# A change to a kernel

A Trainium2 kernel in Tile. Each change is traced through the code before it is run; then its result is given, and at the end why.

## The inputs

From the reference program:

~~~python
D_MODEL = 2048
BATCH = 1
SEQ = 256
DEPTH = 1
N_META = 16
CHUNK = 64
MIX_WIDTH = D_MODEL
GLA_WIDTH = MIX_WIDTH // 2
POOL_WIDTH = MIX_WIDTH - GLA_WIDTH
GLA_HEADS = 4
GLA_DV = GLA_WIDTH // GLA_HEADS
GLA_DK = GLA_DV // 2
GLA_KW = GLA_HEADS * GLA_DK
GATE_RANK = 16
GATE_TAU = 16.0
POOL_WINDOWS = (2, 4, 8, 16)
POOL_GROUPS = len(POOL_WINDOWS)
POOL_GC = POOL_WIDTH // POOL_GROUPS
D_FF = 4 * D_MODEL
EPS = 1e-6
SPLIT_POINTS = (
    GLA_KW,
    2 * GLA_KW,
    2 * GLA_KW + GLA_WIDTH,
    2 * GLA_KW + 2 * GLA_WIDTH,
    2 * GLA_KW + 2 * GLA_WIDTH + GATE_RANK,
)
D_IN = 2 * GLA_KW + 2 * GLA_WIDTH + GATE_RANK + POOL_WIDTH
kernel_name = "hybrid_gla_multiscale_pool_meta"
_drawn_inputs = setup_inputs
def setup_inputs(seed: int = 0) -> dict:
    key = jax.random.key(seed)
    ks = jax.random.split(key, 16)
    f32 = jnp.float32
    nrm = lambda k, shape, s: jax.random.normal(k, shape, f32) * s
    return {
        "x": nrm(ks[0], (BATCH, SEQ, D_MODEL), 1.0),
        "meta_tokens": nrm(ks[1], (N_META, D_MODEL), 1.0),
        "norm1_w": 1.0 + nrm(ks[2], (DEPTH, D_MODEL), 0.02),
        "w_in": nrm(ks[3], (DEPTH, D_MODEL, D_IN), D_MODEL ** -0.5),
        "gate_w2": nrm(ks[4], (DEPTH, GATE_RANK, GLA_KW), GATE_RANK ** -0.5),
        "gate_b": nrm(ks[5], (DEPTH, GLA_KW), 0.1),
        "gla_norm_w": 1.0 + nrm(ks[6], (DEPTH, GLA_DV), 0.02),
        "pool_w": nrm(ks[7], (DEPTH, POOL_GROUPS, POOL_GC, POOL_GC), POOL_GC ** -0.5),
        "pool_scale": 1.0 + nrm(ks[8], (DEPTH, POOL_WIDTH), 0.1),
        "w_out": nrm(ks[9], (DEPTH, MIX_WIDTH, D_MODEL), MIX_WIDTH ** -0.5),
        "norm2_w": 1.0 + nrm(ks[10], (DEPTH, D_MODEL), 0.02),
        "mlp_w1": nrm(ks[11], (DEPTH, D_MODEL, D_FF), D_MODEL ** -0.5),
        "mlp_w2": nrm(ks[12], (DEPTH, D_FF, D_MODEL), D_FF ** -0.5),
        "final_norm_w": 1.0 + nrm(ks[13], (D_MODEL,), 0.02),
    }
def setup_inputs(seed=0):
    import zlib
    import numpy as np
    out = dict(_drawn_inputs(seed))
    spreads = {}
    factors = {'norm1_w': 3.012,
     'gate_b': 3.486,
     'gla_norm_w': 20.308,
     'norm2_w': 10.806,
     'final_norm_w': 21.343,
     'pool_scale': 3.202}
    for name, (base, spread) in spreads.items():
        noise = np.random.default_rng([zlib.crc32(name.encode()), seed]).standard_normal(out[name].shape)
        drawn = base * np.exp(spread * noise) if base else spread * noise
        out[name] = __import__('jax').numpy.asarray(drawn.astype(out[name].dtype))
    for name, factor in factors.items():
        out[name] = (out[name] * factor).astype(out[name].dtype)
    return out
~~~

## The kernel

This version passes the check below.

~~~python
from contextlib import ExitStack
import concourse.bass as bass
import concourse.tile as tile
from concourse import mybir
from concourse._compat import with_exitstack
F32 = mybir.dt.float32
F32R = mybir.dt.float32r
I32 = mybir.dt.int32
AF = mybir.ActivationFunctionType
ALU = mybir.AluOpType
PSUM = bass.MemoryType.PSUM
P = 128
D = 2048
KD = D // P
S = 256
NT = S // P
META = 16
L = META + S
H = 4
DK = 128
DV = 256
RANK = 16
FF = 4 * D
GROUPS = 8
EPS = 1e-6
MAGIC = 0x5F3759DF
C_ID, C_TRI, C_AFT, C_ONE, C_MASK, C_MAFT = 0, 128, 256, 384, 512, 640
N_CONST = 656
@with_exitstack
def hybrid_gla_pool_kernel(
    ctx: ExitStack,
    tc: tile.TileContext,
    wts: bass.AP,
    xT: bass.AP,
    x: bass.AP,
    meta: bass.AP,
    w_glr: bass.AP,
    gate_w2: bass.AP,
    rows: bass.AP,
    cols: bass.AP,
    pool_w: bass.AP,
    const: bass.AP,
    out: bass.AP,
):
    nc = tc.nc
    act, dve, pe = nc.scalar, nc.vector, nc.tensor
    cp = ctx.enter_context(tc.tile_pool(name="cp", bufs=1))
    big = ctx.enter_context(tc.tile_pool(name="big", bufs=1))
    mp = ctx.enter_context(tc.tile_pool(name="mp", bufs=4))
    rawp = ctx.enter_context(tc.tile_pool(name="rawp", bufs=3))
    hip = ctx.enter_context(tc.tile_pool(name="hip", bufs=4))
    lop = ctx.enter_context(tc.tile_pool(name="lop", bufs=4))
    accp = ctx.enter_context(tc.tile_pool(name="accp", bufs=4, space=PSUM))
    gpp = ctx.enter_context(tc.tile_pool(name="gpp", bufs=4, space=PSUM))
    gstack = ctx.enter_context(ExitStack())
    gq = gstack.enter_context(tc.tile_pool(name="gq", bufs=1))
    gt = gstack.enter_context(tc.tile_pool(name="gt", bufs=4))
    def acc():
        return accp.tile([P, 512], F32, tag="acc", name="acc")
    def gp():
        return gpp.tile([P, 512], F32, tag="gp", name="gp")
    def split(raw, hi, lo):
        act.copy(out=hi, in_=raw)
        dve.tensor_tensor(out=lo, in0=raw, in1=hi.bitcast(F32), op=ALU.subtract)
    def raw_chunk(ci, parts=1):
        raw = rawp.tile([P, 2048], F32, tag="raw", name="raw")
        n = 2048 // parts
        for i in range(parts):
            nc.sync.dma_start(out=raw[:, i * n : (i + 1) * n], in_=wts[ci, :, i * n : (i + 1) * n])
        return raw
    def halves(raw):
        res = []
        for hf in range(2):
            hi = hip.tile([P, 1024], F32R, tag="hi", name="hi")
            lo = lop.tile([P, 1024], F32R, tag="lo", name="lo")
            split(raw[:, hf * 1024 : (hf + 1) * 1024], hi, lo)
            res.append((hi, lo))
        return res
    cst = cp.tile([P, N_CONST], F32, name="cst")
    ident = cst[:, C_ID : C_ID + P]
    col = cp.tile([P, 40], F32, name="col")
    n1, n2, psc = col[:, 0:16], col[:, 16:32], col[:, 32:40]
    nc.gpsimd.dma_start(out=col, in_=cols)
    u_hi = big.tile([P, KD, L], F32R, tag="u_hi", name="u_hi")
    u_lo = big.tile([P, KD, L], F32R, tag="u_lo", name="u_lo")
    def load_xT(i):
        st = mp.tile([P, 4, L], F32, tag="m", name="xTs")
        nc.sync.dma_start(out=st, in_=xT[:, 4 * i : 4 * i + 4, :])
        return st
    def make_u(i, st):
        for j in range(4):
            k = 4 * i + j
            act.activation(u_hi[:, k, :], st[:, j, :], AF.Copy, scale=n1[:, k : k + 1])
            dve.scalar_tensor_tensor(
                out=u_lo[:, k, :], in0=st[:, j, :], scalar=n1[:, k : k + 1],
                in1=u_hi[:, k, :].bitcast(F32), op0=ALU.mult, op1=ALU.subtract,
            )
    raw0 = rawp.tile([P, 2048], F32, tag="raw", name="raw")
    xs = [load_xT(0)]
    nc.sync.dma_start(out=raw0[:, 0:1024], in_=wts[0, :, 0:1024])
    xs.append(load_xT(1))
    nc.sync.dma_start(out=raw0[:, 1024:2048], in_=wts[0, :, 1024:2048])
    xs.append(load_xT(2))
    raw1 = raw_chunk(1)
    xs.append(load_xT(3))
    nc.gpsimd.dma_start(out=cst, in_=const)
    glr_raw = gq.tile([P, KD * RANK], F32, name="glr_raw")
    nc.gpsimd.dma_start(out=glr_raw, in_=w_glr)
    g2 = gq.tile([48, 512], F32, name="g2")
    nc.gpsimd.dma_start(out=g2, in_=gate_w2)
    gb = gq.tile([P, 512], F32, name="gb")
    nc.gpsimd.dma_start(out=gb, in_=rows[:, 0:512].partition_broadcast(P))
    gnw = gq.tile([P, DV], F32, name="gnw")
    nc.gpsimd.dma_start(out=gnw, in_=rows[:, 512:768].partition_broadcast(P))
    def rsqrt(dst, ssq, n, parts, w):
        v = cp.tile([P, w], F32, tag="rs_v", name="rs_v", bufs=2)[:parts]
        a = cp.tile([P, w], F32, tag="rs_a", name="rs_a", bufs=2)[:parts]
        dve.tensor_scalar(out=v, in0=ssq, scalar1=1.0 / n, scalar2=EPS, op0=ALU.mult, op1=ALU.add)
        dve.tensor_scalar(
            out=a.bitcast(I32), in0=v.bitcast(I32), scalar1=1, scalar2=None,
            op0=ALU.logical_shift_right,
        )
        dve.tensor_scalar(
            out=dst.bitcast(I32), in0=a.bitcast(I32), scalar1=-1, scalar2=MAGIC,
            op0=ALU.mult, op1=ALU.add,
        )
        for _ in range(3):
            dve.tensor_tensor(out=a, in0=v, in1=dst, op=ALU.mult)
            dve.scalar_tensor_tensor(out=a, in0=a, scalar=-0.5, in1=dst, op0=ALU.mult, op1=ALU.mult)
            dve.scalar_tensor_tensor(out=dst, in0=a, scalar=1.5, in1=dst, op0=ALU.add, op1=ALU.mult)
    ssq1 = cp.tile([P, 3], F32, name="ssq1")
    rstd = cp.tile([P, 3], F32, name="rstd")
    rbc = cp.tile([P, L], F32, name="rbc")
    def rms1():
        dve.memset(ssq1, 1.0)
        for t in range(3):
            n = P if t < 2 else META
            xn = mp.tile([P, D], F32, tag="m", name="xn")
            nc.sync.dma_start(out=xn[:n], in_=x[:, t, :] if t < 2 else meta)
            act.activation(xn[:n], xn[:n], AF.Square, accum_out=ssq1[:n, t : t + 1])
        rsqrt(rstd, ssq1, D, P, 3)
        ps = gp()
        for t in range(3):
            n = P if t < 2 else META
            o = META + t * P if t < 2 else 0
            dg = gt.tile([P, P], F32, tag="sm", name="dg")
            dve.tensor_scalar(
                out=dg[:n, :n], in0=ident[:n, :n], scalar1=rstd[:n, t : t + 1], scalar2=None, op0=ALU.mult
            )
            pe.matmul(ps[:, o : o + n], cst[:n, C_ONE : C_ONE + P], dg[:n, :n], start=True, stop=True)
        dve.tensor_copy(out=rbc, in_=ps[:, :L])
    def ws_strip(raws, lo_t, side=None):
        n = L - lo_t
        ps = [acc(), acc()]
        for c, raw in enumerate(raws):
            if callable(raw):
                raw = raw()
            for hf, (hi, lo) in enumerate(halves(raw)):
                for j in range(4):
                    k = c * 8 + hf * 4 + j
                    for m in range(2):
                        o = ps[m][:, :n]
                        cs = slice(j * 256 + m * P, j * 256 + (m + 1) * P)
                        pe.matmul(o, hi[:, cs], u_hi[:, k, lo_t:L], start=k == 0, stop=False)
                        pe.matmul(o, hi[:, cs], u_lo[:, k, lo_t:L], start=False, stop=False)
                        pe.matmul(o, lo[:, cs], u_hi[:, k, lo_t:L], start=False, stop=k == KD - 1)
            run_side()
        return [p[:, :n] for p in ps]
    def as_chunk(ps, ci, a_hi, a_lo, off, ks, k0, first, last):
        hs = halves(raw_chunk(ci))
        for j in range(4):
            hi, lo = hs[j // 2]
            cs = slice((j % 2) * 512, (j % 2 + 1) * 512)
            k = k0 + j
            for t in range(NT):
                ts = slice(off + t * P, off + (t + 1) * P)
                st, sp = first and j == 0, last and j == 3
                pe.matmul(ps[t], a_hi[:, k, ts], hi[:, cs], start=st, stop=False)
                pe.matmul(ps[t], a_hi[:, k, ts], lo[:, cs], start=False, stop=False)
                pe.matmul(ps[t], a_lo[:, k, ts], hi[:, cs], start=False, stop=sp)
        run_side()
    side = []
    def run_side(n=2):
        for _ in range(min(n, len(side))):
            side.pop(0)()
    make_u(0, xs[0])
    pend = [1, 2, 3]
    ps_first = [acc(), acc()]
    for c, raw in enumerate((raw0, raw1)):
        for hf in range(2):
            hi = hip.tile([P, 1024], F32R, tag="hi", name="hi")
            lo = lop.tile([P, 1024], F32R, tag="lo", name="lo")
            split(raw[:, hf * 1024 : (hf + 1) * 1024], hi, lo)
            if pend:
                i = pend.pop(0)
                make_u(i, xs[i])
            for j in range(4):
                k = c * 8 + hf * 4 + j
                for m in range(2):
                    o = ps_first[m][:, :L]
                    cs = slice(j * 256 + m * P, j * 256 + (m + 1) * P)
                    pe.matmul(o, hi[:, cs], u_hi[:, k, :], start=k == 0, stop=False)
                    pe.matmul(o, hi[:, cs], u_lo[:, k, :], start=False, stop=False)
                    pe.matmul(o, lo[:, cs], u_hi[:, k, :], start=False, stop=k == KD - 1)
    ci = 2
    kp = [p[:, :L] for p in ps_first]
    rms1()
    kT = [gq.tile([P, L], F32, name=f"kT{h}") for h in range(H)]
    def evac_k(h, p):
        dve.tensor_tensor(out=kT[h], in0=p, in1=rbc, op=ALU.mult)
    evac_k(0, kp[0])
    evac_k(1, kp[1])
    def ws_next(lo_t=0):
        nonlocal ci
        a, b = ci, ci + 1
        ci += 2
        return ws_strip([lambda: raw_chunk(a), lambda: raw_chunk(b)], lo_t)
    kp = ws_next()
    evac_k(2, kp[0])
    evac_k(3, kp[1])
    gl = gq.tile([P, KD, 48], F32R, name="gl")
    glr_v = glr_raw.rearrange("p (k c) -> p k c", c=RANK)
    dve.memset(gl.bitcast(F32), 0.0)
    act.copy(out=gl[:, :, 0:16], in_=glr_v)
    dve.tensor_tensor(
        out=gl[:, :, 32:48], in0=glr_v, in1=gl[:, :, 0:16].bitcast(F32), op=ALU.subtract
    )
    ps = acc()
    for k in range(KD):
        pe.matmul(ps[:48, :L], gl[:, k, :], u_hi[:, k, :], start=k == 0, stop=False)
        pe.matmul(ps[:48, :L], gl[:, k, :], u_lo[:, k, :], start=False, stop=k == KD - 1)
    glrT = gq.tile([48, L], F32, name="glrT")
    act.copy(out=glrT, in_=ps[:48, :L])
    lg = [gq.tile([P if t < 2 else META, 512], F32, name=f"lg{t}") for t in range(3)]
    def log_gate(t):
        n = P if t < 2 else META
        o = META + t * P if t < 2 else 0
        ps = gp()
        pe.matmul(ps[:n], glrT[:, o : o + n], g2, start=True, stop=True)
        g = gt.tile([P, 544], F32, tag="tmp", name="g")[:n, :512]
        dve.scalar_tensor_tensor(
            out=g, in0=ps[:n], scalar=rstd[:n, t : t + 1], in1=gb[:n], op0=ALU.mult, op1=ALU.add
        )
        a = gt.tile([P, 544], F32, tag="tmp", name="a")[:n, :512]
        act.activation(a, g, AF.Abs)
        act.activation(a, a, AF.Exp, scale=-1.0)
        act.activation(a, a, AF.Ln, bias=1.0)
        dve.scalar_tensor_tensor(out=lg[t], in0=g, scalar=0.0, in1=a, op0=ALU.min, op1=ALU.subtract)
    eG = [gq.tile([P, S], F32, name=f"eG{h}") for h in range(H)]
    ki = [gq.tile([P, S], F32, name=f"ki{h}") for h in range(H)]
    ke = [gq.tile([P, L], F32, name=f"ke{h}") for h in range(H)]
    ken = [gq.tile([P, 3 * DK], F32, name=f"ken{h}") for h in range(H)]
    def gates(h):
        hs = slice(h * DK, (h + 1) * DK)
        for t in range(2):
            ps = gp()
            pe.matmul(ps[:, :256], lg[t][:, hs], cst[:, C_TRI : C_TRI + 256], start=True, stop=True)
            ts, us = slice(t * P, (t + 1) * P), slice(META + t * P, META + (t + 1) * P)
            act.activation(eG[h][:, ts], ps[:, 0:128], AF.Exp)
            act.activation(ki[h][:, ts], ps[:, 0:128], AF.Exp, scale=-1.0)
            act.activation(ke[h][:, us], ps[:, 128:256], AF.Exp)
        ps = gp()
        pe.matmul(
            ps[:, :META], lg[2][:, hs], cst[:META, C_MAFT : C_MAFT + META], start=True, stop=True
        )
        act.activation(ke[h][:, :META], ps[:, :META], AF.Exp)
        dve.tensor_tensor(out=ki[h], in0=kT[h][:, META:], in1=ki[h], op=ALU.mult)
        dve.tensor_tensor(out=ke[h], in0=kT[h], in1=ke[h], op=ALU.mult)
    def k_natural(h):
        ps = gp()
        for t in range(2):
            pe.transpose(ps[:, t * P : (t + 1) * P], ke[h][:, META + t * P : META + (t + 1) * P], ident)
        pe.transpose(ps[:META, 2 * P : 3 * P], ke[h][:, :META], ident)
        act.copy(out=ken[h][:, : 2 * P], in_=ps[:, : 2 * P])
        act.copy(out=ken[h][:META, 2 * P : 3 * P], in_=ps[:META, 2 * P : 3 * P])
    for t in (2, 0, 1):
        side.append(lambda t=t: log_gate(t))
    for h in range(H):
        side.append(lambda h=h: gates(h))
    for h in range(H):
        side.append(lambda h=h: k_natural(h))
    vn = [gq.tile([P if t < 2 else META, H * DV], F32, name=f"vn{t}") for t in range(3)]
    def values(i, p):
        vT = gt.tile([P, 544], F32, tag="tmp", name="vT")
        for m in range(2):
            act.copy(out=vT[:, m * L : (m + 1) * L], in_=p[m])
        def back():
            for t in range(3):
                n = P if t < 2 else META
                o = META + t * P if t < 2 else 0
                ps = gp()
                for m in range(2):
                    pe.transpose(ps[:n, m * P : (m + 1) * P], vT[:, m * L + o : m * L + o + n], ident)
                act.activation(
                    vn[t][:, i * 256 : (i + 1) * 256], ps[:n, :256], AF.Copy, scale=rstd[:n, t : t + 1]
                )
        side.insert(0, back)
    for i in range(4):
        values(i, ws_next())
    qd = [gq.tile([P, S], F32, name=f"qd{h}") for h in range(H)]
    st_tiles = [mp.tile([P, 2, 4, DV], F32, tag="m", name=f"st{i}") for i in range(2)]
    st = [st_tiles[h // 2][:, h % 2] for h in range(H)]
    sc = [gq.tile([P, S], F32, name=f"sc{h}") for h in range(H)]
    gw = [gq.tile([P, H * DV], F32, name=f"gw{t}") for t in range(2)]
    ssqo = cp.tile([P, 2 * H], F32, name="ssqo")
    rso = cp.tile([P, 2 * H], F32, name="rso")
    def evac_q(h, p):
        dve.tensor_tensor(out=qd[h], in0=p, in1=rbc[:, META:], op=ALU.mult)
        dve.scalar_tensor_tensor(
            out=qd[h], in0=qd[h], scalar=float(DK) ** -0.5, in1=eG[h], op0=ALU.mult, op1=ALU.mult
        )
    def states(h):
        vs = slice(h * DV, (h + 1) * DV)
        ps = gp()
        pe.matmul(ps[:, :DV], ken[h][:META, 2 * P : 3 * P], vn[2][:, vs], start=True, stop=True)
        act.copy(out=st[h][:, 0], in_=ps[:, :DV])
        for c in range(3):
            t, r = c // 2, slice((c % 2) * 64, (c % 2) * 64 + 64)
            ps = gp()
            pe.matmul(ps[:, :DV], ken[h][r, t * P : (t + 1) * P], vn[t][r, vs], start=True, stop=True)
            dve.scalar_tensor_tensor(
                out=st[h][:, c + 1], in0=st[h][:, c], scalar=eG[h][:, c * 64 + 63 : c * 64 + 64],
                in1=ps[:, :DV], op0=ALU.mult, op1=ALU.add,
            )
    def scores(h):
        ps = gp()
        dve.memset(sc[h], 0.0)
        for t in range(2):
            ts = slice(t * P, (t + 1) * P)
            pe.matmul(ps[:, ts], ki[h][:, ts], qd[h][:, ts], start=True, stop=True)
        for t in range(2):
            ts = slice(t * P, (t + 1) * P)
            dve.copy_predicated(
                out=sc[h][:, ts], mask=cst[:, C_MASK : C_MASK + P].bitcast(I32), data=ps[:, ts]
            )
    def output(h, t):
        vs = slice(h * DV, (h + 1) * DV)
        ts = slice(t * P, (t + 1) * P)
        ps = gp()
        pe.matmul(ps[:, :DV], sc[h][:, ts], vn[t][:, vs], start=True, stop=False)
        for c in range(2):
            cs = slice(t * P + c * 64, t * P + c * 64 + 64)
            pe.matmul(
                ps[c * 64 : c * 64 + 64, :DV], qd[h][:, cs], st[h][:, 2 * t + c], start=False, stop=True
            )
        i = t * H + h
        junk = gt.tile([P, 544], F32, tag="tmp", name="junk")[:, :DV]
        act.activation(junk, ps[:, :DV], AF.Square, accum_out=ssqo[:, i : i + 1])
        dve.tensor_tensor(out=gw[t][:, vs], in0=ps[:, :DV], in1=gw[t][:, vs], op=ALU.mult)
    def evac_r(s, ps):
        for t in range(2):
            g = gw[t][:, s * 512 : (s + 1) * 512]
            act.activation(g, ps[t], AF.Silu, scale=rstd[:, t : t + 1])
            for h in range(2):
                dve.tensor_tensor(
                    out=g[:, h * DV : (h + 1) * DV], in0=g[:, h * DV : (h + 1) * DV], in1=gnw, op=ALU.mult
                )
    for i in range(2):
        p = ws_next(META)
        for m in range(2):
            evac_q(2 * i + m, p[m])
            side.append(lambda h=2 * i + m: states(h))
            side.append(lambda h=2 * i + m: scores(h))
    def evac_hl(hi, lo, ps):
        act.copy(out=hi, in_=ps)
        dve.tensor_tensor(out=lo, in0=ps, in1=hi.bitcast(F32), op=ALU.subtract)
    for s in range(2):
        rp = [acc(), acc()]
        for c in range(4):
            as_chunk(rp, ci, u_hi, u_lo, META, 4, 4 * c, c == 0, c == 3)
            ci += 1
        evac_r(s, rp)
        for h in (2 * s, 2 * s + 1):
            for t in range(2):
                side.append(lambda h=h, t=t: output(h, t))
    mg = []
    def gla_norm(t):
        rsqrt(rso[:, t * H : (t + 1) * H], ssqo[:, t * H : (t + 1) * H], DV, P, H)
        for h in range(H):
            vs = slice(h * DV, (h + 1) * DV)
            dve.tensor_scalar(
                out=gw[t][:, vs], in0=gw[t][:, vs], scalar1=rso[:, t * H + h : t * H + h + 1],
                scalar2=None, op0=ALU.mult,
            )
    def gla_T(t, b):
        if not mg:
            mg.append(mp.tile([P, 8, S], F32R, tag="m", name="mg_hi"))
            mg.append(mp.tile([P, 8, S], F32R, tag="m", name="mg_lo"))
        ps = gp()
        for j in range(4):
            k = b * 4 + j
            pe.transpose(ps[:, j * P : (j + 1) * P], gw[t][:, k * P : (k + 1) * P], ident)
        pv = ps.rearrange("p (j c) -> p j c", c=P)
        ts = slice(t * P, (t + 1) * P)
        evac_hl(mg[0][:, 4 * b : 4 * b + 4, ts], mg[1][:, 4 * b : 4 * b + 4, ts], pv)
    for t in range(2):
        side.append(lambda t=t: gla_norm(t))
    for t in range(2):
        for b in range(2):
            side.append(lambda t=t, b=b: gla_T(t, b))
    mo = []
    def pooling(g, p):
        pu = gt.tile([P, 2, L], F32, tag="tmp", name="pu")
        for m in range(2):
            dve.tensor_tensor(out=pu[:, m], in0=p[m], in1=rbc, op=ALU.mult)
        pw = gt.tile([P, 2, 256], F32, tag="pw", name="pw", bufs=2)
        nc.gpsimd.dma_start(out=pw, in_=pool_w[:, g])
        def rest():
            cur, lo = pu, 0
            for i in range(g + 1):
                w = 1 << i
                nxt = gt.tile([P, 2, L], F32, tag="tmp", name="win")
                lo += w
                dve.tensor_tensor(
                    out=nxt[:, :, lo:], in0=cur[:, :, lo:], in1=cur[:, :, lo - w : L - w], op=ALU.add
                )
                cur = nxt
            y = gt.tile([P, 2, L], F32, tag="tmp", name="y")
            dve.scalar_tensor_tensor(
                out=y[:, :, META:], in0=cur[:, :, META:], scalar=1.0 / (2 << g), in1=pu[:, :, META:],
                op0=ALU.mult, op1=ALU.subtract,
            )
            if not mo:
                mo.append(mp.tile([P, 8, S], F32R, tag="m", name="mo_hi"))
                mo.append(mp.tile([P, 8, S], F32R, tag="m", name="mo_lo"))
            for m in range(2):
                ps = gp()
                for k in range(2):
                    pe.matmul(
                        ps[:, :S], pw[:, k, m * P : (m + 1) * P], y[:, k, META:], start=k == 0, stop=k == 1
                    )
                c = 2 * g + m
                act.activation(mo[0][:, c], ps[:, :S], AF.Copy, scale=psc[:, c : c + 1])
                dve.scalar_tensor_tensor(
                    out=mo[1][:, c], in0=ps[:, :S], scalar=psc[:, c : c + 1],
                    in1=mo[0][:, c].bitcast(F32), op0=ALU.mult, op1=ALU.subtract,
                )
        return rest
    for g in range(4):
        p = ws_next()
        r = pooling(g, p)
        if g < 3:
            side.append(r)
        else:
            while side:
                side.pop(0)()
            r()
    gstack.close()
    lp = ctx.enter_context(tc.tile_pool(name="lp", bufs=1))
    zt = ctx.enter_context(tc.tile_pool(name="zt", bufs=3))
    h = lp.tile([P, NT, D], F32, name="h")
    for t in range(NT):
        nc.sync.dma_start(out=h[:, t, :], in_=x[:, t, :])
    fw = lp.tile([P, D], F32, name="fw")
    nc.gpsimd.dma_start(out=fw, in_=rows[:, 768 : 768 + D].partition_broadcast(P))
    ssq2 = cp.tile([P, NT, 4], F32, name="ssq2")
    rs2 = cp.tile([P, NT], F32, name="rs2")
    tot = cp.tile([P, NT], F32, name="tot")
    ssq3 = cp.tile([P, NT, 4], F32, name="ssq3")
    rs3 = cp.tile([P, NT], F32, name="rs3")
    u2_hi = big.tile([P, KD, S], F32R, tag="u_hi", name="u2_hi")
    u2_lo = big.tile([P, KD, S], F32R, tag="u_lo", name="u2_lo")
    def add_h(ps, s, ssq):
        for t in range(NT):
            hs = h[:, t, s * 512 : (s + 1) * 512]
            dve.tensor_tensor(out=hs, in0=ps[t], in1=hs, op=ALU.add)
            if ssq is not None:
                junk = zt.tile([P, 512], F32, tag="r", name="junk2")
                act.activation(junk, hs, AF.Square, accum_out=ssq[:, t, s : s + 1])
    def make_u2(s):
        for t in range(NT):
            ps = gp()
            for j in range(4):
                k = 4 * s + j
                pe.transpose(ps[:, j * P : (j + 1) * P], h[:, t, k * P : (k + 1) * P], ident)
            ts = slice(t * P, (t + 1) * P)
            for j in range(4):
                k = 4 * s + j
                pj = ps[:, j * P : (j + 1) * P]
                act.activation(u2_hi[:, k, ts], pj, AF.Copy, scale=n2[:, k : k + 1])
                dve.scalar_tensor_tensor(
                    out=u2_lo[:, k, ts], in0=pj, scalar=n2[:, k : k + 1],
                    in1=u2_hi[:, k, ts].bitcast(F32), op0=ALU.mult, op1=ALU.subtract,
                )
    wo = {}
    for src, s in (("g", 0), ("g", 1), ("o", 0), ("o", 1), ("g", 2), ("o", 2), ("g", 3), ("o", 3)):
        if src == "g":
            wo[s] = [acc(), acc()]
        a = mg if src == "g" else mo
        for c in range(2):
            as_chunk(wo[s], ci, a[0], a[1], 0, 4, 4 * c, src == "g" and c == 0, src == "o" and c == 1)
            ci += 1
        if src == "o":
            add_h(wo[s], s, ssq2)
            make_u2(s)
    for t in range(NT):
        dve.tensor_reduce(out=tot[:, t : t + 1], in_=ssq2[:, t, :], axis=mybir.AxisListType.X, op=ALU.add)
    rsqrt(rs2, tot, D, P, NT)
    dve.tensor_tensor(out=rs2, in0=rs2, in1=rs2, op=ALU.mult)
    rz = {}
    def mlp1(g):
        nonlocal ci
        z_hi = mp.tile([P, 8, S], F32R, tag="m", name="z_hi")
        z_lo = mp.tile([P, 8, S], F32R, tag="m", name="z_lo")
        rz[g] = (z_hi, z_lo)
        for s in range(2):
            ps = [acc(), acc()]
            for c in range(4):
                as_chunk(ps, ci, u2_hi, u2_lo, 0, 4, 4 * c, c == 0, c == 3)
                ci += 1
            for t in range(NT):
                r = zt.tile([P, 512], F32, tag="r", name="r")
                act.activation(r, ps[t], AF.Relu, scale=rs2[:, t : t + 1])
                q = zt.tile([P, 512], F32, tag="q", name="q")
                dve.scalar_tensor_tensor(
                    out=q, in0=ps[t], scalar=0.0, in1=r, op0=ALU.max, op1=ALU.mult
                )
                pt = gp()
                for j in range(4):
                    pe.transpose(pt[:, j * P : (j + 1) * P], q[:, j * P : (j + 1) * P], ident)
                pv = pt.rearrange("p (j c) -> p j c", c=P)
                ts = slice(t * P, (t + 1) * P)
                evac_hl(z_hi[:, 4 * s : 4 * s + 4, ts], z_lo[:, 4 * s : 4 * s + 4, ts], pv)
    def mlp2(g):
        nonlocal ci
        z_hi, z_lo = rz.pop(g)
        for s in range(4):
            ps = [acc(), acc()]
            for c in range(2):
                as_chunk(ps, ci, z_hi, z_lo, 0, 4, 4 * c, c == 0, c == 1)
                ci += 1
            add_h(ps, s, ssq3 if g == GROUPS - 1 else None)
    mlp1(0)
    for g in range(1, GROUPS):
        mlp1(g)
        mlp2(g - 1)
    mlp2(GROUPS - 1)
    for t in range(NT):
        dve.tensor_reduce(out=tot[:, t : t + 1], in_=ssq3[:, t, :], axis=mybir.AxisListType.X, op=ALU.add)
    rsqrt(rs3, tot, D, P, NT)
    for t in range(NT):
        for s in range(2):
            hs = h[:, t, s * 1024 : (s + 1) * 1024]
            dve.scalar_tensor_tensor(
                out=hs, in0=hs, scalar=rs3[:, t : t + 1], in1=fw[:, s * 1024 : (s + 1) * 1024],
                op0=ALU.mult, op1=ALU.mult,
            )
            nc.sync.dma_start(out=out[t * P : (t + 1) * P, s * 1024 : (s + 1) * 1024], in_=hs)
def _weights(np, w_in, w_out, w1, w2):
    def ws(a):
        n = a.shape[1] // 256
        b = a.reshape(2, 8, P, n, 256).transpose(3, 0, 2, 1, 4)
        return b.reshape(n * 2, P, 2048)
    def st(a):
        c, n = a.shape[0] // 512, a.shape[1] // 512
        b = a.reshape(c, 4, P, n, 512).transpose(3, 0, 2, 1, 4)
        return b.reshape(n, c, P, 2048)
    parts = [ws(w_in[:, 512:2048]), ws(w_in[:, 0:512])]
    parts.append(st(w_in[:, 2048:3072]).reshape(-1, P, 2048))
    parts.append(ws(w_in[:, 3088:4112]))
    o = st(w_out)
    for s, half in ((0, 0), (1, 0), (0, 1), (1, 1), (2, 0), (2, 1), (3, 0), (3, 1)):
        parts.append(o[s, 2 * half : 2 * half + 2])
    a, b = st(w1), st(w2)
    def m1(g):
        parts.append(a[2 * g : 2 * g + 2].reshape(-1, P, 2048))
    def m2(g):
        parts.append(b[:, 2 * g : 2 * g + 2].reshape(-1, P, 2048))
    m1(0)
    for g in range(1, GROUPS):
        m1(g)
        m2(g - 1)
    m2(GROUPS - 1)
    return np.concatenate(parts, axis=0)
def _constants(np):
    c = np.zeros((P, N_CONST), np.float32)
    i = np.arange(P)
    same = (i[:, None] // 64) == (i[None, :] // 64)
    upto = same & (i[:, None] <= i[None, :])
    c[:, C_ID : C_ID + P] = np.eye(P)
    c[:, C_TRI : C_TRI + P] = upto / 16.0
    c[:, C_AFT : C_AFT + P] = (same & (i[:, None] > i[None, :])) / 16.0
    c[:, C_ONE : C_ONE + P] = 1.0
    c[:, C_MASK : C_MASK + P] = upto
    j = np.arange(META)
    c[:META, C_MAFT : C_MAFT + META] = (j[:, None] > j[None, :]) / 16.0
    return c
def kernel(**inputs):
    import numpy as np
    import concourse.bacc as bacc
    from concourse.bass_utils import run_bass_kernel_spmd
    f = {n: np.asarray(a) for n, a in inputs.items()}
    x, meta = f["x"][0], f["meta_tokens"]
    w_in = f["w_in"][0]
    seq = np.concatenate([meta, x], axis=0)
    g2 = np.zeros((48, 512), np.float32)
    g2[0:16] = f["gate_w2"][0]
    g2[32:48] = f["gate_w2"][0]
    arrays = {
        "wts": _weights(np, w_in, f["w_out"][0], f["mlp_w1"][0], f["mlp_w2"][0]),
        "xT": seq.T.reshape(KD, P, L).transpose(1, 0, 2),
        "x": x.reshape(NT, P, D).transpose(1, 0, 2),
        "meta": meta,
        "w_glr": w_in[:, 3072:3088].reshape(KD, P, RANK).transpose(1, 0, 2).reshape(P, KD * RANK),
        "gate_w2": g2,
        "rows": np.concatenate([f["gate_b"][0], f["gla_norm_w"][0], f["final_norm_w"]])[None, :],
        "cols": np.concatenate(
            [f["norm1_w"][0].reshape(KD, P).T, f["norm2_w"][0].reshape(KD, P).T,
             f["pool_scale"][0].reshape(8, P).T], axis=1),
        "pool_w": f["pool_w"][0].reshape(4, 2, P, 256).transpose(2, 0, 1, 3),
        "const": _constants(np),
    }
    arrays = {f"in_{n}": np.ascontiguousarray(a) for n, a in arrays.items()}
    nc = bacc.Bacc("TRN2", target_bir_lowering=False, num_devices=1)
    args = [
        nc.dram_tensor(n, a.shape, mybir.dt.from_np(a.dtype), kind="ExternalInput").ap()
        for n, a in arrays.items()
    ]
    args.append(nc.dram_tensor("out_0", (S, D), F32, kind="ExternalOutput").ap())
    with tile.TileContext(nc) as tc:
        hybrid_gla_pool_kernel(tc, *args)
    r = run_bass_kernel_spmd(nc, [arrays], core_ids=[0])
    return np.asarray(r.results[0]["out_0"]).reshape(1, S, D)
~~~

## The check

Each version is built for the chip and then run in the instruction-level simulator with its race detector on. The run must end, and the outputs must be finite and agree with the reference within bounds. A version can fail by a data race, a semaphore race, a deadlock, NaN or inf, wrong values, a read of memory that it has not written, or a refusal by the build. The simulator fills memory that was never written with NaN and refuses most reads of bytes that still belong to an earlier tile. Tile gives a tile its slot at its first write; tiles of one tag take their slots in the order in which the code first writes them, while other ready work may be reordered; a deadlock over slots is found when the kernel is built.

## Change 1, to the kernel above

~~~diff
--- before.py
+++ after.py
@@ -62,6 +62,10 @@
     def split(raw, hi, lo):
         act.copy(out=hi, in_=raw)
         dve.tensor_tensor(out=lo, in0=raw, in1=hi.bitcast(F32), op=ALU.subtract)
+    side = []
+    def run_side(n=1):
+        for _ in range(min(n, len(side))):
+            side.pop(0)()
     def raw_chunk(ci, parts=1):
         raw = rawp.tile([P, 2048], F32, tag="raw", name="raw")
         n = 2048 // parts
@@ -78,40 +82,29 @@
         return res
     cst = cp.tile([P, N_CONST], F32, name="cst")
     ident = cst[:, C_ID : C_ID + P]
-    col = cp.tile([P, 40], F32, name="col")
-    n1, n2, psc = col[:, 0:16], col[:, 16:32], col[:, 32:40]
-    nc.gpsimd.dma_start(out=col, in_=cols)
+    col = cp.tile([P, 24], F32, name="col")
+    n2, psc = col[:, 0:16], col[:, 16:24]
+    one = cp.tile([P, 1], F32, name="one")
+    dve.memset(one, 1.0)
+    warm = cp.tile([P, 1], F32, name="warm")
+    act.activation(warm, one, AF.Ln)
     u_hi = big.tile([P, KD, L], F32R, tag="u_hi", name="u_hi")
     u_lo = big.tile([P, KD, L], F32R, tag="u_lo", name="u_lo")
-    def load_xT(i):
-        st = mp.tile([P, 4, L], F32, tag="m", name="xTs")
-        nc.sync.dma_start(out=st, in_=xT[:, 4 * i : 4 * i + 4, :])
+    def load_x(k0, n):
+        st = mp.tile([P, 4, L + 1], F32, tag="m", name="xTs")
+        nc.sync.dma_start(out=st[:, :n], in_=xT[:, k0 : k0 + n, :])
         return st
-    def make_u(i, st):
-        for j in range(4):
-            k = 4 * i + j
-            act.activation(u_hi[:, k, :], st[:, j, :], AF.Copy, scale=n1[:, k : k + 1])
-            dve.scalar_tensor_tensor(
-                out=u_lo[:, k, :], in0=st[:, j, :], scalar=n1[:, k : k + 1],
-                in1=u_hi[:, k, :].bitcast(F32), op0=ALU.mult, op1=ALU.subtract,
-            )
-    raw0 = rawp.tile([P, 2048], F32, tag="raw", name="raw")
-    xs = [load_xT(0)]
-    nc.sync.dma_start(out=raw0[:, 0:1024], in_=wts[0, :, 0:1024])
-    xs.append(load_xT(1))
-    nc.sync.dma_start(out=raw0[:, 1024:2048], in_=wts[0, :, 1024:2048])
-    xs.append(load_xT(2))
-    raw1 = raw_chunk(1)
-    xs.append(load_xT(3))
-    nc.gpsimd.dma_start(out=cst, in_=const)
+    def make_u(k, st):
+        w = st[:, L : L + 1]
+        act.activation(u_hi[:, k, :], st[:, :L], AF.Copy, scale=w)
+        dve.scalar_tensor_tensor(
+            out=u_lo[:, k, :], in0=st[:, :L], scalar=w,
+            in1=u_hi[:, k, :].bitcast(F32), op0=ALU.mult, op1=ALU.subtract,
+        )
     glr_raw = gq.tile([P, KD * RANK], F32, name="glr_raw")
-    nc.gpsimd.dma_start(out=glr_raw, in_=w_glr)
     g2 = gq.tile([48, 512], F32, name="g2")
-    nc.gpsimd.dma_start(out=g2, in_=gate_w2)
     gb = gq.tile([P, 512], F32, name="gb")
-    nc.gpsimd.dma_start(out=gb, in_=rows[:, 0:512].partition_broadcast(P))
     gnw = gq.tile([P, DV], F32, name="gnw")
-    nc.gpsimd.dma_start(out=gnw, in_=rows[:, 512:768].partition_broadcast(P))
     def rsqrt(dst, ssq, n, parts, w):
         v = cp.tile([P, w], F32, tag="rs_v", name="rs_v", bufs=2)[:parts]
         a = cp.tile([P, w], F32, tag="rs_a", name="rs_a", bufs=2)[:parts]
@@ -179,45 +172,63 @@
                 pe.matmul(ps[t], a_hi[:, k, ts], lo[:, cs], start=False, stop=False)
                 pe.matmul(ps[t], a_lo[:, k, ts], hi[:, cs], start=False, stop=sp)
         run_side()
-    side = []
-    def run_side(n=2):
-        for _ in range(min(n, len(side))):
-            side.pop(0)()
-    make_u(0, xs[0])
-    pend = [1, 2, 3]
-    ps_first = [acc(), acc()]
-    for c, raw in enumerate((raw0, raw1)):
+    kp = [acc() for _ in range(H)]
+    for c in range(4):
+        raw = rawp.tile([P, 2048], F32, tag="raw", name="raw")
+        xs = {}
+        if c == 0:
+            steps = ((0, 1), (1, 1), (2, 2))
+        else:
+            steps = ((0, 4),)
+        for o, n in steps:
+            st = load_x(4 * c + o, n)
+            for j in range(n):
+                xs[o + j] = st[:, j]
+            nc.sync.dma_start(
+                out=raw[:, o * 512 : (o + n) * 512], in_=wts[c, :, o * 512 : (o + n) * 512]
+            )
+        w = []
         for hf in range(2):
             hi = hip.tile([P, 1024], F32R, tag="hi", name="hi")
             lo = lop.tile([P, 1024], F32R, tag="lo", name="lo")
-            split(raw[:, hf * 1024 : (hf + 1) * 1024], hi, lo)
-            if pend:
-                i = pend.pop(0)
-                make_u(i, xs[i])
-            for j in range(4):
-                k = c * 8 + hf * 4 + j
-                for m in range(2):
-                    o = ps_first[m][:, :L]
-                    cs = slice(j * 256 + m * P, j * 256 + (m + 1) * P)
+            for j in (2 * hf, 2 * hf + 1):
+                make_u(4 * c + j, xs[j])
+                cs = slice((j % 2) * 512, (j % 2 + 1) * 512)
+                split(raw[:, j * 512 : (j + 1) * 512], hi[:, cs], lo[:, cs])
+            w.append((hi, lo))
+        for jj in ((0,), (1,), (2, 3)) if c == 0 else ((0, 1), (2, 3)) if c < 3 else ((0, 1, 2, 3),):
+            for m in range(H):
+                for j in jj:
+                    k = 4 * c + j
+                    hi, lo = w[j // 2]
+                    o = kp[m][:, :L]
+                    cs = slice((j % 2) * 512 + m * P, (j % 2) * 512 + (m + 1) * P)
                     pe.matmul(o, hi[:, cs], u_hi[:, k, :], start=k == 0, stop=False)
                     pe.matmul(o, hi[:, cs], u_lo[:, k, :], start=False, stop=False)
                     pe.matmul(o, lo[:, cs], u_hi[:, k, :], start=False, stop=k == KD - 1)
-    ci = 2
-    kp = [p[:, :L] for p in ps_first]
-    rms1()
+    ci = 4
+    nc.gpsimd.dma_start(out=col, in_=cols)
+    nc.gpsimd.dma_start(out=glr_raw, in_=w_glr)
+    nc.gpsimd.dma_start(out=cst, in_=const)
+    nc.gpsimd.dma_start(out=g2, in_=gate_w2)
+    nc.gpsimd.dma_start(out=gb, in_=rows[:, 0:512].partition_broadcast(P))
+    nc.gpsimd.dma_start(out=gnw, in_=rows[:, 512:768].partition_broadcast(P))
     kT = [gq.tile([P, L], F32, name=f"kT{h}") for h in range(H)]
-    def evac_k(h, p):
-        dve.tensor_tensor(out=kT[h], in0=p, in1=rbc, op=ALU.mult)
-    evac_k(0, kp[0])
-    evac_k(1, kp[1])
+    for m in range(H):
+        if m % 2:
+            dve.tensor_copy(out=kT[m], in_=kp[m][:, :L])
+        else:
+            act.copy(out=kT[m], in_=kp[m][:, :L])
+    def norm_k():
+        for m in range(H):
+            dve.tensor_tensor(out=kT[m], in0=kT[m], in1=rbc, op=ALU.mult)
+    side.append(rms1)
+    side.append(norm_k)
     def ws_next(lo_t=0):
         nonlocal ci
         a, b = ci, ci + 1
         ci += 2
         return ws_strip([lambda: raw_chunk(a), lambda: raw_chunk(b)], lo_t)
-    kp = ws_next()
-    evac_k(2, kp[0])
-    evac_k(3, kp[1])
     gl = gq.tile([P, KD, 48], F32R, name="gl")
     glr_v = glr_raw.rearrange("p (k c) -> p k c", c=RANK)
     dve.memset(gl.bitcast(F32), 0.0)
@@ -467,21 +478,20 @@
             if ssq is not None:
                 junk = zt.tile([P, 512], F32, tag="r", name="junk2")
                 act.activation(junk, hs, AF.Square, accum_out=ssq[:, t, s : s + 1])
-    def make_u2(s):
-        for t in range(NT):
-            ps = gp()
-            for j in range(4):
-                k = 4 * s + j
-                pe.transpose(ps[:, j * P : (j + 1) * P], h[:, t, k * P : (k + 1) * P], ident)
-            ts = slice(t * P, (t + 1) * P)
-            for j in range(4):
-                k = 4 * s + j
-                pj = ps[:, j * P : (j + 1) * P]
-                act.activation(u2_hi[:, k, ts], pj, AF.Copy, scale=n2[:, k : k + 1])
-                dve.scalar_tensor_tensor(
-                    out=u2_lo[:, k, ts], in0=pj, scalar=n2[:, k : k + 1],
-                    in1=u2_hi[:, k, ts].bitcast(F32), op0=ALU.mult, op1=ALU.subtract,
-                )
+    def make_u2(s, t):
+        ps = gp()
+        for j in range(4):
+            k = 4 * s + j
+            pe.transpose(ps[:, j * P : (j + 1) * P], h[:, t, k * P : (k + 1) * P], ident)
+        ts = slice(t * P, (t + 1) * P)
+        for j in range(4):
+            k = 4 * s + j
+            pj = ps[:, j * P : (j + 1) * P]
+            act.activation(u2_hi[:, k, ts], pj, AF.Copy, scale=n2[:, k : k + 1])
+            dve.scalar_tensor_tensor(
+                out=u2_lo[:, k, ts], in0=pj, scalar=n2[:, k : k + 1],
+                in1=u2_hi[:, k, ts].bitcast(F32), op0=ALU.mult, op1=ALU.subtract,
+            )
     wo = {}
     for src, s in (("g", 0), ("g", 1), ("o", 0), ("o", 1), ("g", 2), ("o", 2), ("g", 3), ("o", 3)):
         if src == "g":
@@ -492,7 +502,8 @@
             ci += 1
         if src == "o":
             add_h(wo[s], s, ssq2)
-            make_u2(s)
+            for t in range(NT):
+                side.append(lambda s=s, t=t: make_u2(s, t))
     for t in range(NT):
         dve.tensor_reduce(out=tot[:, t : t + 1], in_=ssq2[:, t, :], axis=mybir.AxisListType.X, op=ALU.add)
     rsqrt(rs2, tot, D, P, NT)
@@ -515,12 +526,14 @@
                 dve.scalar_tensor_tensor(
                     out=q, in0=ps[t], scalar=0.0, in1=r, op0=ALU.max, op1=ALU.mult
                 )
-                pt = gp()
-                for j in range(4):
-                    pe.transpose(pt[:, j * P : (j + 1) * P], q[:, j * P : (j + 1) * P], ident)
-                pv = pt.rearrange("p (j c) -> p j c", c=P)
-                ts = slice(t * P, (t + 1) * P)
-                evac_hl(z_hi[:, 4 * s : 4 * s + 4, ts], z_lo[:, 4 * s : 4 * s + 4, ts], pv)
+                def turn(s=s, t=t, q=q):
+                    pt = gp()
+                    for j in range(4):
+                        pe.transpose(pt[:, j * P : (j + 1) * P], q[:, j * P : (j + 1) * P], ident)
+                    pv = pt.rearrange("p (j c) -> p j c", c=P)
+                    ts = slice(t * P, (t + 1) * P)
+                    evac_hl(z_hi[:, 4 * s : 4 * s + 4, ts], z_lo[:, 4 * s : 4 * s + 4, ts], pv)
+                side.append(turn)
     def mlp2(g):
         nonlocal ci
         z_hi, z_lo = rz.pop(g)
@@ -555,7 +568,7 @@
         c, n = a.shape[0] // 512, a.shape[1] // 512
         b = a.reshape(c, 4, P, n, 512).transpose(3, 0, 2, 1, 4)
         return b.reshape(n, c, P, 2048)
-    parts = [ws(w_in[:, 512:2048]), ws(w_in[:, 0:512])]
+    parts = [st(w_in[:, 512:1024]).reshape(-1, P, 2048), ws(w_in[:, 1024:2048]), ws(w_in[:, 0:512])]
     parts.append(st(w_in[:, 2048:3072]).reshape(-1, P, 2048))
     parts.append(ws(w_in[:, 3088:4112]))
     o = st(w_out)
@@ -598,14 +611,14 @@
     g2[32:48] = f["gate_w2"][0]
     arrays = {
         "wts": _weights(np, w_in, f["w_out"][0], f["mlp_w1"][0], f["mlp_w2"][0]),
-        "xT": seq.T.reshape(KD, P, L).transpose(1, 0, 2),
+        "xT": np.concatenate([seq, f["norm1_w"]], axis=0).T.reshape(KD, P, L + 1).transpose(1, 0, 2),
         "x": x.reshape(NT, P, D).transpose(1, 0, 2),
         "meta": meta,
         "w_glr": w_in[:, 3072:3088].reshape(KD, P, RANK).transpose(1, 0, 2).reshape(P, KD * RANK),
         "gate_w2": g2,
         "rows": np.concatenate([f["gate_b"][0], f["gla_norm_w"][0], f["final_norm_w"]])[None, :],
         "cols": np.concatenate(
-            [f["norm1_w"][0].reshape(KD, P).T, f["norm2_w"][0].reshape(KD, P).T,
+            [f["norm2_w"][0].reshape(KD, P).T,
              f["pool_scale"][0].reshape(8, P).T], axis=1),
         "pool_w": f["pool_w"][0].reshape(4, 2, P, 256).transpose(2, 0, 1, 3),
         "const": _constants(np),
~~~

### Trace

1. The hunks, in order.
 - `side`/`run_side` move up and the default becomes `n=1`, formerly `n=2`.
 - `col` shrinks to 24 columns. `one` and `warm` are new in `cp`. `load_x`/`make_u` take the norm weight from column L of the `xTs` tile (tag `m`). The early gpsimd loads are removed here.
 - The first strips become four k-chunks into `kp = [acc() for _ in range(H)]`, using tags `raw`, `hi`, `lo`, `m`.
 - The constant loads come after that loop. `kT` is copied raw from PSUM, and `rms1` and `norm_k` go onto `side`.
 - `make_u2` and the transposes in `mlp1` go onto `side`.
 - The host side changes `wts` order, `xT` width and `cols`.

2. First strip. `wts` chunks 0..3 come from `st(w_in[:, 512:1024])`: c=4, n=1, each [P, 4*512], with sub-block j holding k = 4*chunk + j. The kernel reads `raw[:, j*512:(j+1)*512]` with head m at `m*P`, and `lo`/`hi` use `(j % 2)*512`. At c=0 the steps (0,1),(1,1),(2,2) cover blocks 0..3; at c=3, (0,4) covers all. k runs 0..15 with `start=k == 0` and `stop=k == KD - 1`. Four `acc` tiles take the four `accp` slots, one bank each, so no `start` clears another group's bits. `ci = 4` matches four chunks in place of ws chunks 0..3. The layout agrees.

3. `xT` is now [P, 16, 273]: `seq` (272 rows) plus `norm1_w` (1, 2048). `load_x(k0, n)` writes `st[:, :n]`, and column 272 is the scale, a [P,1] operand in SBUF. The tile is 4*273*4 = 4368 bytes, under the 8192 that tag `m` already holds. `col` now carries norm2 at 0:16 and pool_scale at 16:24, matching the host order. `one` is memset before `act.activation(warm, one, AF.Ln)`; Ln of 1 is 0, finite. These close.

4. The late loads: do `cst`, `glr_raw`, `gb` get a reader before their DMA in program order? The first strip touches none of them. `ident` is used first inside `rms1`, which runs from `side` later; `gl` follows the `glr_raw` load. Closed.

5. `kT` and `rms1`. `kT[m]` is written by a VectorE or ScalarE copy, which may read PSUM. `norm_k` multiplies by `rbc` in place, and `rms1` is ahead of it in the queue. Who needs `rstd` and `rbc`? The list after the k section is rms1, norm_k, log_gate 2, 0, 1, gates 0..3, k_natural 0..3. `ws_strip` calls `run_side()` once per entry of `raws`, two per strip, one item each.
 - values strip 0 pops rms1, norm_k; then `values(0)` inserts back0 at the front.
 - strip 1 pops back0, log_gate(2); back1 is inserted.
 - strip 2 pops back1, log_gate(0); back2 is inserted.
 - strip 3 pops back2, log_gate(1); back3 is inserted.
 So `rstd` exists before back0, and all three `lg` tiles exist before gates(0). That part closes.

6. The q strips: is `eG[h]` written before `evac_q(h)` reads it? The queue entering them is back3, gates(0..3), k_natural(0..3). `ws_next(META)` for i=0 makes two calls, popping back3 and gates(0). Immediately after, `evac_q(0, p[0])` reads `eG[0]`, which gates(0) wrote. Next, `evac_q(1, p[1])` executes `in1=eG[h]` with h=1. The only writer is `act.activation(eG[h][:, ts], ps[:, 0:128], AF.Exp)` in gates(1), still in `side`. Nothing else writes `eG[1]`; it is a fresh `gq` tile. In the old code `n=2` gave four pops per strip, so the gates were ahead of this point. The read comes first in program order, so no dependency can put the write before it: `eG[1]` is read with no contents.

7. Next trip, i=1: states(0), scores(0), states(1), scores(1) were appended behind, and two pops give gates(1), gates(2). `evac_q(2)` finds `eG[2]`; `evac_q(3)` reads `eG[3]` before gates(3). The same fault, a second time.

8. Continuing the queue. After the q strips it holds gates(3), k_natural 0..3 and eight states/scores: 13. The r chunks make eight pops and add eight outputs: 13. gla_norm and gla_T add six: 19. The four pooling strips pop eight, ending with sc1, states(2), scores(2), states(3), scores(3) and three outputs. By then `pu` for g=0..3 holds all four `gt` slots of tag `tmp`, because each `rest` is queued behind. The final drain next runs an `output`, whose `junk` needs a `tmp` slot, while the `pu` tiles are released only by `rest` calls later in the order. That is a slot cycle too, but it lies after step 6 in program order.

9. `make_u2` deferral: the s=3 pair is pushed after the last `wo` chunk and popped after `mlp1(0)` chunks 0 and 1; k=12..15 is first read in chunk 3. s=0, 1, 2 are popped by the two chunks that follow each. Closed.

10. `turn`: defaults bind s, t, q, and `z_hi` comes from its own `mlp1` call. The pairs pushed by s=1 of `mlp1(g)` are popped in the next eight chunks, before `mlp2(g)`; for g=7 that is `mlp2(6)`'s chunks. `q` has three slots and at most two turns wait when the next pair starts. Closed.

11. Weighing: step 6 is certain on every schedule, since the reader of `eG[1]` precedes any writer in the traced order. Step 8 is also a certain cycle, found by the build if the earlier read lets it get that far. The earlier event is the read of a tile nobody has written, so the forecast is that failure, with the slot deadlock as the alternative label.

Verdict before the run: it reads memory that it has not written, or goes out of bounds (chance of passing: 2 in 100).

### Result

The version deadlocked.

~~~text
DeadlockException: Deadlock detected!
Tile pw_2147 (needed by I-2148, InstDMACopy from kernel.py::418) is waiting for a slot of tag 'pw' (without tag= or offset=, a tile's tag is its name) of pool 'gt' (bufs=2); all of that tag's slots are held by pw_1870, pw_2011.
Tile hi_2551 (needed by I-2553, InstTensorCopy from kernel.py::63) is waiting for a slot of tag 'hi' (without tag= or offset=, a tile's tag is its name) of pool 'hip' (bufs=4); all of that tag's slots are held by hi_2481, hi_2485, hi_2515, hi_2519.
Tile junk_2290 (needed by I-2291, InstActivation from kernel.py::359) is waiting for a slot of tag 'tmp' of pool 'gt' (bufs=4); all of that tag's slots are held by pu_1867, pu_2008, pu_2144, pu_2281.
Tile gp_2314 (needed by I-2315, InstMatmult from kernel.py::351) is waiting for a slot of tag 'gp' (without tag= or offset=, a tile's tag is its name) of pool 'gpp' (bufs=4); all of that tag's slots are held by gp_2286, gp_2293, gp_2300, gp_2307.
Tile raw_2651 (needed by I-2652, InstDMACopy from kernel.py::73) is waiting for a slot of tag 'raw' (without tag= or offset=, a tile's tag is its name) of pool 'rawp' (bufs=3); all of that tag's slots are held by raw_2549, raw_2583, raw_2617.
If the tiles on a line above must be live at the same time, raise bufs= for their tag or give some of them another tag.
  line 633, in kernel: with tile.TileContext(nc) as tc:
~~~

## Trying a fix

Step 8's cycle: `junk_2290` waits on tag `tmp`, held by pu_1867, pu_2008, pu_2144 and pu_2281. `ws_strip` must again pop two entries per chunk, which also cures steps 6 and 7; `n=1` can stay for `as_chunk`, where steps 9 and 10 need no more.

~~~diff
--- before.py
+++ after.py
@@ -158,5 +158,5 @@
                         pe.matmul(o, hi[:, cs], u_lo[:, k, lo_t:L], start=False, stop=False)
                         pe.matmul(o, lo[:, cs], u_hi[:, k, lo_t:L], start=False, stop=k == KD - 1)
-            run_side()
+            run_side(2)
         return [p[:, :n] for p in ps]
     def as_chunk(ps, ci, a_hi, a_lo, off, ks, k0, first, last):
~~~

The four value strips pop sixteen entries: thirteen queued and three `back` calls, so all gates precede `evac_q`. The r chunks clear four states/scores and four outputs singly. Pooling starts with ten entries; the last outputs run before the first `pu`, and `rest` for g=0 runs in strip g=2 with two `pu` held plus `win` and `y`: four slots. The remaining risk is a fault elsewhere in the change that the deadlock hid, such as values. Chance of passing: 88 in 100.

The patched version passed the check.

The run confirms that two pops per chunk in `ws_strip` pass the check; the patched version was not run on a chip. The patch cures the fault for the check by reordering deferred work and adds no wait. It gives up the change's single pop per chunk in those strips, while `as_chunk` keeps it. Setting the default in `run_side` back to 2 would also give `ws_strip` two pops per chunk. That steps 6 and 7 would fail alone was not tested.

## Why change 1 failed

The rule comes from the check: Tile gives a tile its slot at its first write, and tiles of one tag are first written in code order. A tile therefore never gets a slot when every slot of its tag is held by a tile whose last use needs a later tile of that tag. Here `junk` waits for a `pu` tile to be released, and the `rest` calls that release them need `win` and `y` tiles of the same tag that come after `junk`. Before the change, four pops per strip ran the outputs before the first `pu` and the first two `rest` calls before the third `pu`.

On a chip. The build stops while the instructions are being ordered, so no program exists and nothing reaches a chip.

The trace in hindsight. Step 11 went wrong. Step 8 had already traced the cycle, but step 11 ranked it second because "the earlier event is the read of a tile nobody has written". That assumed that program order decides which fault is met first. The check states that a slot deadlock is found when the kernel is built, while the rule on unwritten memory is the simulator's, which needs a built program. The message fits this: the exception arises at `with tile.TileContext(nc) as tc:`.

Steps 6 and 7 hold in the code: with `n=1`, `evac_q(1)` and `evac_q(3)` precede `gates(1)` and `gates(3)`. What that read alone would have produced was not run. The patched version lacks it: four pops per strip run all four `gates` during the value strips.

To carry over. When a change alters how many deferred closures are queued or run per strip, replay the queue to its final drain and count tiles of each tag still waiting for a queued reader. If a slot cycle and an unwritten read both follow, expect the cycle to be reported first, since the build finds it.
